# A change to a kernel

A Trainium2 kernel in Tile. Each change is traced through the code before it is run; then its result is given, and at the end why.

## The reference

~~~python
import numpy as np
def setup_inputs():
    m, k, n = 4096, 4096, 4096
    return {
        "a": np.random.randn(m, k).astype(np.float32),
        "b": np.random.randn(k, n).astype(np.float32),
        "alpha": np.float32(0.01),
    }
def reference(a: np.ndarray, b: np.ndarray, alpha: np.float32) -> np.ndarray:
    x = np.matmul(a, b)
    return np.where(x > 0, x, alpha * x)
import numpy as _np_drawn
_drawn = setup_inputs
def setup_inputs():
    _np_drawn.random.seed(242238721)
    return _drawn()
~~~

## The kernel

This version passes the check below. Parts that the changes do not touch are left out, as marked.

~~~python
from contextlib import ExitStack
import concourse.bass as bass
import concourse.tile as tile
from concourse import mybir
from concourse._compat import with_exitstack
from concourse.masks import make_identity
P = 128
DT = mybir.dt.float16
BF16 = mybir.dt.bfloat16
FP32 = mybir.dt.float32
U32 = mybir.dt.uint32
SQUARE = mybir.ActivationFunctionType.Square
I32 = mybir.dt.int32
ADD = mybir.AluOpType.add
SUB = mybir.AluOpType.subtract
MULT = mybir.AluOpType.mult
MAX = mybir.AluOpType.max
MIN = mybir.AluOpType.min
LE = mybir.AluOpType.is_le
GE = mybir.AluOpType.is_ge
X = mybir.AxisListType.X
XY = mybir.AxisListType.XY
KC = 8
KW = KC * P
KU = 4
RUNS = [2, 1]
NT = 512
MT = 4
RM = MT * P
TURNS = [[0], [0, 1], [1, 2, 3], [2, 3]]
CACHED = 2
LAST = 1
OTHERS = (0, 3)
KEPT_T = {CACHED: 1, 0: 2, 3: 2}
KEPT_IN = {(LAST, 0): 0, (LAST, 1): 0, (0, 0): 1, (0, 1): 1, (3, 0): 1, (3, 1): 0}
EVEN = 4.0
GREATEST = 1e7
LEAST = 1.0
# ... lines 39 to 46 left out
):
    nc = tc.nc
    M, K = a.shape
# ... lines 50 to 52 left out
    G = M // (2 * RM)
    J = N // (2 * NT)
    small_pool = ctx.enter_context(tc.tile_pool(name="small", bufs=1))
    a_pool = ctx.enter_context(tc.tile_pool(name="ablk", bufs=2))
    x_pool = ctx.enter_context(tc.tile_pool(name="x", bufs=3))
    b_pool = ctx.enter_context(tc.tile_pool(name="bblk", bufs=2))
    a16_pool = ctx.enter_context(tc.tile_pool(name="a16", bufs=3))
    c_pool = ctx.enter_context(tc.tile_pool(name="c", bufs=2))
    dram_pool = ctx.enter_context(tc.tile_pool(name="kept", bufs=1, space=bass.MemoryType.DRAM))
    psum_pool = ctx.enter_context(tc.tile_pool(name="psum", bufs=1, space=bass.MemoryType.PSUM))
    ident = small_pool.tile([P, P], DT, name="ident")
    make_identity(nc, ident)
    ctx.enter_context(tc.manual_schedule())
    w = small_pool.tile([P, NT], DT, name="w")
    nc.vector.memset(w, 0.0)
    x = small_pool.tile([P, 8], FP32, name="x")
    nc.vector.memset(x, 0.0)
    b_two = [x_pool.tile([P, KC // 2, 2 * NT], FP32, name="b_in", tag="x") for _ in range(2)]
    b_in = [b_two[c // 4][:, c % 4, :] for c in range(KC)]
    a_in = x_pool.tile([P, MT, KW], FP32, name="a_in", tag="x")
# ... lines 73 to 80 left out
    wp = psum_pool.tile([P, NT], FP32, name="wp", tag="ps3")
    for _ in range(11):
        nc.tensor.matmul(wp, w[:, :P], w, start=True, stop=True)
    at = {}
    bt = {}
    def new_a(g, h, u):
        if (g, h, u) not in at:
            tag = f"a{h + 1}{u // 2 + 1}"
            at[g, h, u] = a_pool.tile([P, KC // 2, RM, 2], DT, name=tag, tag=tag)
        return at[g, h, u]
    def new_b(j, u, nt):
        if (j, u, nt) not in bt:
            tag = f"b{u // 2 + 1}{nt + 1}"
            bt[j, u, nt] = b_pool.tile([P, KC, NT], DT, name=tag, tag=tag)
        return bt[j, u, nt]
    def load_a(row, k0, kw, tiles, to, dt=DT):
        kc = kw // P
        held = []
        def fetch():
            a16 = a16_pool.tile([P, 4 * tiles, kw // 4], dt, name="a16")
            for q in range(4):
                src = a[row:row + tiles * P, k0 + q * kw // 4:k0 + (q + 1) * kw // 4]
                nc.gpsimd.dma_start(a16[32 * q:32 * q + 32], src.rearrange("(g i) w -> i g w", i=32))
            held.append(a16)
        def turn(t0=0, t1=tiles):
            parts = to(t0, t1)
            n = kc // 2 // len(parts)
            src = (held[0][:, 4 * t0:4 * t1, :].rearrange("p g w -> p (g w)").bitcast(U32)
                   .rearrange("p (g j c) -> p g c j", j=32, c=kc // 2))
            for i, part in enumerate(parts):
                nc.vector.transpose(
                    part.rearrange("p c m e -> p c (m e)").bitcast(U32)
                    .rearrange("p c (g i) -> p g c i", i=32),
                    src[:, :, i * n:(i + 1) * n, :],
                )
        turn.held = held
        return fetch, turn
    def pieces_a(g, h, u, urgent=False):
        if u >= 2 or g:
            return [whole_half(g, h, mt, u // 2) for mt in range(MT) if u % 2 == 0]
        tiles = 2 * RUNS[u]
        kw = KW // RUNS[u]
        def piece(mt, tiles, r):
            def to(t0, t1):
                rows = slice((mt + t0) * P, (mt + t1) * P)
                return [new_a(g, h, u)[:, r * kw // P // 2:(r + 1) * kw // P // 2, rows, :]]
            row = ((g * 2 + h) * MT + mt) * P
            return load_a(row, u * KW + r * kw, kw, tiles, to)
        pieces = [piece(mt, tiles, r) for mt in range(0, MT, tiles) for r in range(RUNS[u])]
        if urgent:
            pieces[:1] = [piece(mt, 2, 0) for mt in range(0, MT, 2)]
        return pieces
    def whole_half(g, h, mt, half):
        def to(t0, t1):
            rows = slice((mt + t0) * P, (mt + t1) * P)
            return [new_a(g, h, 2 * half + k)[:, :, rows, :] for k in range(2)]
        return load_a(((g * 2 + h) * MT + mt) * P, half * 2 * KW, 2 * KW, 1, to)
    def rows_of(mat, u, c, wide, whole):
        if u >= 2 or whole:
            per = 2 * KC
            k0 = u // 2 * 2 * KW
            c += u % 2 * KC
        else:
            per = KC // RUNS[u]
            k0 = u * KW + c // per * per * P
        return mat[k0:k0 + per * P, :].rearrange("(p c) n -> p c n", p=P)[:, c % per:c % per + wide, :]
    def b_rows(j, u, c, wide, nt=None, whole=False):
        n0 = j * 2 * NT + (nt or 0) * NT
        return rows_of(b[:, n0:n0 + (2 * NT if nt is None else NT)], u, c, wide, whole)
    def load_b(j, u, c, wide, nt):
        nc.gpsimd.dma_start(new_b(j, u, nt)[:, c:c + wide, :], b_rows(j, u, c, wide, nt))
    def place(g, h, mt, j, nt):
        row = ((g * 2 + h) * MT + mt) * P
        col = (j * 2 + nt) * NT
        return out[row:row + P, col:col + NT]
    def places(g, h, mt, j, nt):
        row = ((g * 2 + h) * MT + mt) * P
        col = (j * 2 + nt) * NT
        return out[row:row + 2 * P, col:col + NT].rearrange("(m p) n -> p m n", p=P)
    def a_cols(t, c, mt):
        return t[:, c // 2, mt * P:(mt + 1) * P, c % 2]
    def new_bank(i):
        return psum_pool.tile([P, NT], FP32, name="ps", tag=f"ps{i}")
    stats = small_pool.tile([P, 3, 2, 16], FP32, name="stats")
# ... lines 165 to 167 left out
    class Measure:
        def __init__(self, which, parts, pairs, room=None):
            self.which, self.parts, self.pairs, self.room = which, parts, pairs, room
            self.held = []
        def place(self, n):
            if self.room is not None:
                return self.room[n] if isinstance(self.room, list) else self.room[:, n]
            return a16_pool.tile([P, 2048], BF16, name="sq", tag="a16")
        def square(self, n):
            to = self.place(n)
            nc.scalar.activation(to, self.parts[n], SQUARE)
            self.held.append(to)
        def begin(self):
            for n in range(3):
                self.square(n)
        def end(self):
            total, *more = self.held[:3]
            nc.vector.tensor_add(total, total, more[0])
            if len(self.held) == 3:
                self.square(3)
            nc.vector.tensor_add(total, total, more[1])
            nc.vector.tensor_add(total, total, self.held[3])
            fold(self.which, total, self.place(2), self.pairs)
    def fold(which, total, turned, pairs, weight=1.0):
# ... lines 192 to 197 left out
        r = small_pool.tile([P, 16], FP32, name="r")
# ... lines 199 to 206 left out
        for n, op in enumerate((MAX, MIN, ADD)):
            nc.vector.tensor_tensor(stats[:, n, which], stats[:, n, which], r, op)
    def halves(t):
        t = t.rearrange("p x y -> p (x y)") if len(t.shape) == 3 else t.rearrange("p c m e -> p (c m e)")
        return [t[:, :2048], t[:, 2048:]]
    def mm(ps, h, u, mt, nt, c, first, last):
        nc.tensor.matmul(
            ps, a_cols(at[0, h, u], c, mt), bt[0, u, nt][:, c, :],
            start=first, stop=last,
        )
    steps = [
        (t // 2, t % 2, u, i == 0, i == len(turn) - 1)
        for t, turn in enumerate(TURNS)
        for i, u in enumerate(turn)
    ]
# ... lines 222 to 225 left out
    for i, (_, h, u, _, _) in enumerate(steps):
        made = pieces_a(0, h, u, i == 1) if i else []
        more = []
# ... lines 229 to 231 left out
        seen.add(u)
        new.append(bool(more))
        brought = [fetch for fetch, _ in made]
        ahead_of_a = 2 if i == 4 else 0
        fetches.append(brought[:3] + more[:ahead_of_a] + brought[3:] + more[ahead_of_a:])
        turns.append([turn for _, turn in made])
    part = {}
    stores = []
    def leaky(t):
        nc.vector.scalar_tensor_tensor(t, t, alpha, t, op0=MULT, op1=MAX if alpha <= 1 else MIN)
    def spill(t, h, mt, banks):
        for nt in range(2):
            kept = part[h][:, mt, nt * NT:(nt + 1) * NT]
            if t == 0:
                if nt:
                    nc.vector.tensor_copy(kept, banks[mt, nt])
                else:
                    nc.scalar.copy(kept, banks[mt, nt])
            else:
                nc.vector.tensor_add(kept, banks[mt, nt], kept)
    def leave_first(h, mt):
        kept = part[h][:, mt, :]
        leaky(kept)
        row = (h * MT + mt) * P
        if h == 0:
            nc.sync.dma_start(out[row:row + P, :2 * NT], kept)
        else:
            stores.append((out[row:row + P, :2 * NT], kept))
    runs = RUNS[0]
    rw = per * P
    a_rounded = a_pool.tile([P, MT, KW], DT, name="a_rounded", tag="a22")
    order = [("b", 0), ("a", 0, 0, 1), ("a", 1, 0, 1), ("a", 2, 0, 1), ("a", 3, 0, 1)]
    order += [("b", 1), ("b", 2), ("a", 0, 1, 2), ("b", 3), ("a", 2, 1, 1), ("a", 3, 1, 1)]
    order += [("b", c) for c in range(4, KC)]
    for what, i, *more in order:
        if what == "a":
            r, tiles = more
            k = slice(r * rw, (r + 1) * rw)
            src = a[i * P:(i + tiles) * P, k].rearrange("(t p) k -> p t k", p=P)
            if (i, r) != (0, 0):
                nc.sync.dma_start(a_in[:, i:i + tiles, k], src)
        elif i:
            nc.sync.dma_start(b_in[i], b_rows(0, 0, i, 1)[:, 0, :])
    a0 = new_a(0, 0, 0)
    both = []
    def round_a(i, r, tiles):
        k = slice(r * rw, (r + 1) * rw)
        nc.vector.tensor_copy(a_rounded[:, i:i + tiles, k], a_in[:, i:i + tiles, k])
    def turn_a(i, r, tiles):
        k = slice(r * rw, (r + 1) * rw)
        shared = r and tiles == 1
        if shared and i == MT - 1:
            turned = both.pop()
        else:
            tag = "ps7" if r else f"ps{4 + i}"
            turned = psum_pool.tile([P, per, 2 if r else 1, P], DT, name="turned", tag=tag)
        if shared and i < MT - 1:
            both.append(turned)
        cols = a_rounded[:, :, k].rearrange("m t (p c) -> m t c p", c=per)
# ... lines 291 to 299 left out
        copy = nc.vector.tensor_copy if r else nc.scalar.copy
        copy(to, turned)
    def round_b(i):
        for nt, copy in ((0, nc.scalar.copy), (1, nc.vector.tensor_copy)):
            copy(new_b(0, 0, nt)[:, i, :], b_in[i][:, nt * NT:(nt + 1) * NT])
    there = {"a": [], "b": []}
    waiting = []
    late = []
    banks = {}
    open_bank = {"late": False}
    def mm0(mt, c, nt, stop=False):
        if (mt, nt) == (MT - 1, 1) and not open_bank["late"]:
            late.append(c)
            return
        started = (mt, nt) in banks
        if not started:
            banks[mt, nt] = new_bank(2 * mt + nt)
        mm(banks[mt, nt], 0, 0, mt, nt, c, not started, stop)
    def work(keep=0):
        now = waiting[:len(waiting) - keep]
        del waiting[:len(now)]
        for nt in range(2):
            for mt, c in now:
                mm0(mt, c, nt)
    def ahead(n):
        return next(m for m in range(len(order) - n) if order[n + 1 + m][0] == "b")
    round_a(*order[1][1:])
    for n, (what, i, *more) in enumerate(order):
        if what == "a":
            r, tiles = more
            if n > 1:
                round_a(i, r, tiles)
            turn_a(i, r, tiles)
            work(2 if r and ahead(n) else 0)
            there["a"] += [(i + t, r) for t in range(tiles)]
            waiting += [(i + t, c) for t in range(tiles) for c in there["b"] if c // per == r]
        else:
            round_b(i)
            work()
            there["b"].append(i)
            waiting += [(mt, i) for mt, r in there["a"] if i // per == r]
            if n < len(order) - 1:
                work(2 if ahead(n) else 1)
        if (what, i) == ("b", 3):
            nc.gpsimd.tensor_copy(x[:, :1], new_b(0, 0, 0)[:, 3, :1])
        if (what, i) == ("a", MT - 1) and more[0]:
            open_bank["late"] = True
            for c in late:
                mm0(MT - 1, c, 1)
    room = x_pool.tile([P, 4, KC // 2 * RM], BF16, name="room", tag="x")
    part[0] = x_pool.tile([P, MT, 2 * NT], FP32, name="part", tag="x")
    for fetch in fetches[1]:
        fetch()
    for nt in range(2):
        for mt, c in waiting:
            mm0(mt, c, nt, stop=c == KC - 1)
    turns[1][0](0, 1)
    for mt in range(MT):
        spill(0, 0, mt, banks)
        if mt == 0:
            turns[1][0](1, 2)
    turns[1][1]()
    turns[1][2]()
    for fetch in fetches[2]:
        fetch()
    c_rooms = [c_pool.tile([P, 2048], BF16, name="sq", tag=f"c{n % 2}") for n in range(4)]
    first_columns = [
        Measure(1, halves(bt[0, 0, nt]) + halves(bt[0, 1, nt]), False, places)
        for nt, places in enumerate((room, c_rooms))]
    for i in range(1, len(steps)):
        t, h, u, first, last = steps[i]
        head = 0 if not new[i] else KC // 2 if last else KC
        groups = [([(mt, c) for c in range(head) for mt in range(MT)], None)]
        if i == 4:
            groups[0][0].sort(key=lambda x: (x[1] // 2, x[0] == MT - 1))
        if i == 1:
            head = KC // RUNS[u]
            groups = [([(mt, c) for mt in range(MT) for c in range(head)], None)]
        groups += [([(mt, c) for c in range(head, KC)], mt if last else None) for mt in range(MT)]
        following = turns[i + 1] if i + 1 < len(steps) else []
        where = [0, 3] if len(following) < 4 else range(4)
        if i > 1 and i + 1 < len(steps):
            for fetch in fetches[i + 1]:
                fetch()
        if i == 5:
            for u, nt in ((u, nt) for u in range(2) for nt in range(2)):
                for c in range(0, KC, 4):
                    load_b(1, u, c, 4, nt)
        t, h, u, first, last = steps[i]
        if first:
            banks = {(mt, nt): new_bank(2 * mt + nt) for mt in range(MT) for nt in range(2)}
            if h not in part:
                part[h] = x_pool.tile([P, MT, 2 * NT], FP32, name="part", tag="x")
        for g, (todo, leaves) in enumerate(groups):
            for mt, c in todo:
                for nt in range(2):
                    mm(banks[mt, nt], h, u, mt, nt, c, first and c == 0, last and c == KC - 1)
            if i == 5 and g > 1:
                spill(t, h, leaves, banks)
            for piece, turn in enumerate(following):
                if where[piece] == g:
                    turn()
            if leaves is not None and (i != 5 or g == 1):
                spill(t, h, leaves, banks)
            if leaves is not None and t and i != 5:
                leave_first(h, leaves)
        if i == 3:
            for m in first_columns:
                m.begin()
        if i == 4:
            for m in first_columns:
                m.end()
        if i == 5:
            for mt in range(MT):
                leave_first(h, mt)
        if i == 5:
            first_measure = Measure(0, halves(at[0, 1, 0]) + halves(at[0, 1, 1]), True, room)
            first_measure.begin()
            last_columns = [
                Measure(1, halves(bt[0, 2, nt]) + halves(bt[0, 3, nt]), False, places)
                for nt, places in enumerate((room, c_rooms))]
            for n in range(4):
                last_columns[1].square(n)
        if i == 6:
            first_measure.end()
            for n in range(4):
                last_columns[0].square(n)
    last_columns[0].end()
    kept = dram_pool.tile([2, KU * KW, NT], DT, name="kept")
    kept_t = {(name, j): dram_pool.tile([2, P, KC * NT], DT, name=f"kept_{name}_{j}")
              for name in ("t3", "t2") for j in KEPT_T}
    kept_half = {j: dram_pool.tile([2, 2, P, KC * NT], DT, name=f"kept_half{j}") for j in (LAST, *OTHERS)}
    regions = [(0, j) for j in range(1, J)]
    regions += [(g, j) for g in range(1, G) for j in ([2, 0, 3, 1] if g < G - 1 else [2, 0, 1, 3])]
    def fetch_b(i, quads, ks):
        if i >= len(regions):
            return
        for half, nt in quads:
            for k in ks:
                fetch_unit(i, 2 * half + k, nt)
    def move_t(name, j, t, k, out, queue=nc.sync):
        ends = kept_t[name, j][k], t.rearrange("p c n -> p (c n)")
        queue.dma_start(*(ends if out else ends[::-1]))
    def fetch_unit(i, u, nt, later=False):
        g, j = regions[i]
        half = u // 2
        t = b_pool.tile([P, KC, NT], DT, name="b", tag=f"b{half + 1}{nt + 1}")
# ... lines 447 to 449 left out
        if g > KEPT_T.get(j, G) and (half, nt) == (0, 1):
            move_t("t3", j, t, u, False)
        elif g and j == CACHED:
            nc.sync.dma_start(t, rows_of(kept[nt], u, 0, KC, True))
        elif half and g > KEPT_IN.get((j, nt), G):
            nc.sync.dma_start(t.rearrange("p c n -> p (c n)"), kept_half[j][u - 2, nt])
# ... lines 456 to 464 left out
    whole_s = {}
    def a_sum(to, x0, x1, op):
        f = lambda t: t.rearrange("p c m e -> p (c m e)")
        nc.vector.tensor_tensor(f(to), f(x0), f(x1), op)
    def new_s(g, name):
        t = whole_s[g, name] = x_pool.tile([P, 2, KC // 2, RM, 2], DT, name=name, tag="x")
        for k in range(2):
            s[g, name, k] = t[:, k]
        return t
    def sum_a(g, name):
        blk = lambda h, half, k: at[g, h, 2 * half + k]
        if name != "s3" and (g, name, 0) not in s:
            new_s(g, name)
        for k in range(2):
            if name == "s1":
                a_sum(s[g, "s1", k], blk(1, 0, k), blk(1, 1, k), ADD)
            elif name == "s2":
                a_sum(s[g, "s2", k], s[g, "s1", k], blk(0, 0, k), SUB)
            elif name == "s3":
                s[g, "s3", k] = blk(1, 0, k)
                a_sum(s[g, "s3", k], blk(0, 0, k), blk(1, 0, k), SUB)
            else:
                a_sum(s[g, "s4", k], blk(0, 1, k), s[g, "s2", k], SUB)
    def operand(g, name, k):
        if name[0] == "s":
            return s[g, name, k]
        return at[g, int(name[1]) - 1, 2 * (int(name[2]) - 1) + k]
    def b_sum(to, x0, x1, op):
        f = lambda t: t.rearrange("p c n -> p (c n)")
        nc.vector.tensor_tensor(f(to), f(x0), f(x1), op)
    def measure(i, which, x, y):
        if which:
            tiles = [have_b[i, 2 * x + k, y] for k in ((1, 0) if regions[i][0] else (0, 1))]
        else:
            tiles = [at[regions[i][0], x, 2 * y + k] for k in range(2)]
        parts = halves(tiles[0]) + halves(tiles[1])
        return Measure(which, parts, not which)
    junk = small_pool.tile([P, NT], BF16, name="junk")
    rows_made = []
    def square_rows(piece, n, to):
        for q in range(4):
            nc.scalar.activation(junk, piece[:, q, :], SQUARE, accum_out=to[:, 4 * n + q:4 * n + q + 1])
    def note_rows(but=0):
        while len(rows_made) > but:
            r = rows_made.pop(0)
            for n, op in enumerate((MAX, MIN, ADD)):
                nc.vector.tensor_tensor(stats[:, n, 0], stats[:, n, 0], r, op)
    def judge(line):
        ends = small_pool.tile([P, 3, 2], FP32, name="ends")
        for n, op in enumerate((MAX, MIN, ADD)):
            nc.vector.tensor_reduce(ends[:, n], stats[:, n], axis=X, op=op)
        lines = dram_pool.tile([P, 6], FP32, name="lines")
        nc.sync.dma_start(lines, ends.rearrange("p n w -> p (n w)"))
        nc.sync.dma_start(line, lines.rearrange("p k -> (p k)").rearrange("(o k) -> o k", o=1))
        yield
        by = line.rearrange("o (p n w) -> o n w p", n=3, w=2)
        most, least, total, ok, more = (
            small_pool.tile([1, 2], FP32, name=name) for name in ("most", "least", "total", "ok", "more"))
        for t, n, op in ((most, 0, MAX), (least, 1, MIN), (total, 2, ADD)):
            nc.vector.tensor_reduce(t, by[:, n], axis=X, op=op)
        nc.vector.tensor_scalar(more, least, EVEN, None, op0=MULT)
        nc.vector.tensor_tensor(ok, most, more, LE)
        for t, limit, op in ((most, GREATEST, LE), (least, LEAST, GE), (total, 1e30, LE)):
            nc.vector.tensor_scalar(more, t, limit, None, op0=op)
            nc.vector.tensor_tensor(ok, ok, more, MULT)
        good = small_pool.tile([1, 1], I32, name="good")
        nc.vector.tensor_tensor(good, ok[:, :1], ok[:, 1:], MULT)
        yield good
    A11, A12, A22 = (0, 0, 0), (0, 0, 1), (0, 1, 1)
    B11, B12, B21, B22 = ((1, half, nt) for half in range(2) for nt in range(2))
    EARLY = {
        (1, 3): [B11], (1, 1): [B11], (2, 3): [B21], (2, 1): [B12], (3, 1): [B21],
    }
    MEASURED = {
        (0, 1): (None, [B22], B12, B11), (0, 2): (B21, [B22, A22, A11], B12, A12),
        (3, 3): (B22, [], None, None),
    }
    PRODUCTS = [("a11", 0, 0), ("a12", 1, 0), ("s2", 0, 0), ("s3", 0, 1), ("s1", 0, 0), ("a22", 1, 0), ("s4", 1, 1)]
    HALF = NT // 2
    QUARTER = KC * HALF
    kept_s2 = dram_pool.tile([2, P, KC * RM], DT, name="kept_s2")
    kept_q = {name: dram_pool.tile([4, P, QUARTER], DT, name=f"kept_q{name}") for name in ("a22", "s4", "s1")}
    FIRST = {(2, 0), (2, 3), (3, 0), (3, 1), (3, 3)}
    kept_s3 = dram_pool.tile([P, QUARTER], DT, name="kept_s3")
    kept_x21 = {name: dram_pool.tile([P, QUARTER], DT, name=f"kept_x{name}") for name in ("a22", "s4")}
    side = 0
    def a_quarter(t):
        return t.rearrange("p (c m e) -> p c m e", m=HALF, e=2)
    def b_quarter(t):
        return t.rearrange("p (c n) -> p c n", n=HALF)
    def quarters_of_b(i, half, nt):
        return {(k, n): have_b[i, 2 * half + k, nt][:, :, n * HALF:(n + 1) * HALF]
                for k in range(2) for n in range(2)}
    def quarters_of_a(g, name):
        return {(h, k): operand(g, name, k)[:, :, h * HALF:(h + 1) * HALF, :] for h in range(2) for k in range(2)}
    def t3_of_b(y):
        nc.vector.tensor_tensor(y[0, 1], y[1, 1], y[0, 1], SUB)
    def sums_of_b(y, to, some=(2, 4, 1)):
        tt = nc.vector.tensor_tensor
        f = lambda n: b_quarter(to[n])
        if 2 in some:
            tt(f(2), y[0, 1], y[0, 0], ADD)
        if 4 in some:
            tt(f(4), y[1, 0], f(2), SUB)
        if 1 in some:
            tt(f(1), y[1, 1], f(2), SUB)
    def sums_of_a(g, name, room, some=(1, 2, 3, 4), made=None):
        x = {key: q.rearrange("p c m e -> p c (m e)") for key, q in quarters_of_a(g, name).items()}
        made = {} if made is None else made
        def make(n, x0, x1, op):
            if n not in some:
                return
            made[n] = room(n)
            f = lambda t: made[t].rearrange("p (c m) -> p c m", m=2 * HALF) if isinstance(t, int) else x[t]
            nc.vector.tensor_tensor(f(n), f(x0), f(x1), op)
            nc.sync.dma_start(kept_q[name][n - 1], made[n])
        make(1, (1, 0), (1, 1), ADD)
        make(2, 1, (0, 0), SUB)
        make(3, (0, 0), (1, 0), SUB)
        make(4, (0, 1), 2, SUB)
    def x21(g, name):
        return operand(g, name, 0)[:, :, HALF:, :]
    def by_chunk(t):
        return t.rearrange("p c m e -> p c (m e)") if len(t.shape) == 4 else t.rearrange("p (c m) -> p c m", m=2 * HALF)
    def keep_x21(g, name):
        if g < G - 1:
            nc.sync.dma_start(by_chunk(kept_x21[name]), by_chunk(x21(g, name)))
    def load_x21(g, name):
        if g:
            for c in range(KC // 2):
                nc.sync.dma_start(by_chunk(x21(g, name))[:, c], by_chunk(kept_x21[name])[:, c])
    def sums_of_s3(g, some, room=None):
        x = {key: by_chunk(q) for key, q in quarters_of_a(g, "s3").items()}
        rooms = s3_rooms(g)
        sx = {n: by_chunk(room) for n, room in rooms.items()}
        for n in some:
            if n == 4:
                sx[4] = by_chunk(room)
            x0, x1, op = {1: (x[1, 0], x[1, 1], ADD), 2: (sx[1], x[0, 0], SUB),
                          3: (x[0, 0], x[1, 0], SUB), 4: (x[0, 1], sx[2], SUB)}[n]
            nc.vector.tensor_tensor(sx[n], x0, x1, op)
            if n == 4:
                nc.sync.dma_start(kept_s3, room)
    def s3_rooms(g):
        return {1: x21(g, "a22"), 2: x21(g, "s4"), 3: x21(g, "s3")}
    def load_sums(name, to, which, queue=nc.sync):
        for n in which:
            queue.dma_start(to[n], kept_q[name][n - 1])
    def quarter_product(xq, yq, to, first=False, by_row=False, banks=1):
        order = [(c, m) for c in range(KC) for m in range(2)]
        if by_row:
            order = [(c, m) for m in range(2) for c in range(KC)]
        for c, m in order:
            rows = slice(m * P, (m + 1) * P)
            nc.tensor.matmul(
                to[m], xq[:, c // 2, rows, c % 2], yq[:, c, :],
                start=first and c == 0 and m < banks, stop=c == KC - 1, skip_group_check=True,
            )
    def into(bank):
        return [bank[:, m * HALF:(m + 1) * HALF] for m in range(2)]
    def pair(bank):
        return bank.rearrange("p (m n) -> p m n", m=2)
    def new_a16(_=None):
        return a16_pool.tile([P, QUARTER], DT, name="q16", tag="a16")
    def load_s2(g, k, later=False):
        t = s[g, "s2", k]
        if later:
            nc.vector.memset(t[:, 0, :1, :1], 0.0)
        nc.sync.dma_start(t.rearrange("p c m e -> p (c m e)"), kept_s2[k])
    def keep_s2(g):
        for k in range(2):
            nc.sync.dma_start(kept_s2[k], s[g, "s2", k].rearrange("p c m e -> p (c m e)"))
    def next_a(g, h, half):
        made = [p for k in range(2) for p in pieces_a(g, h, 2 * half + k)]
        return made
    in_quarters = False
    Y, Z = [4, 5, 6, 7], [0, 1, 2, 3]
    for i, (g, j) in enumerate(regions):
        ks = (1, 0) if in_quarters else (0, 1)
        late_s2 = in_quarters
        final = i == len(regions) - 1
        turning = i + 1 < len(regions) and regions[i + 1][0] != g
        B = lambda half, nt, k: have_b[i, 2 * half + k, nt]
        in_first = (g, j) in FIRST
        if in_first:
            shared_bank = Z[1]
            Y, Z = [Z[2], Z[3], Y[0], Z[0]], [Y[1], Y[2], Z[1], Y[3]]
        else:
            Y, Z = Z, Y
        def keep_half(nt, behind=False):
            for k in ks if KEPT_IN.get((j, nt)) == g else ():
                t = B(1, nt, k).rearrange("p c n -> p (c n)")
                if behind:
                    nc.vector.tensor_copy(t[:, :1], t[:, :1])
                nc.sync.dma_start(kept_half[j][k, nt], t)
        def product(n, banks, first):
            name, half, nt = PRODUCTS[n]
            if in_first:
                for k in ks:
                    for q in (0, 1, 3, 2):
                        for c in range(KC):
                            for m, to in enumerate(into(banks[q])):
                                nc.tensor.matmul(
                                    to, a_cols(operand(g, name, k), c, q // 2 * 2 + m),
                                    B(half, nt, k)[:, c, q % 2 * HALF:(q % 2 + 1) * HALF],
                                    start=False, stop=(k, c) == (ks[-1], KC - 1), skip_group_check=True,
                                )
                return
            ks_here = (0, 1) if n == 0 and second_of_group else ks
            todo = [(k, c) for k in ks_here for c in range(KC)]
            order = [(mt, k, c) for k, c in todo for mt in range(MT)]
            if n == 0 or n == 2 and in_fourth:
                order[-16:] = [(mt, k, c) for mt in range(MT) for k, c in todo[-4:]]
            elif n == 1:
                order[:16] = [(mt, k, c) for mt in range(MT) for k, c in todo[:4]]
            if n == 0 and late_s2:
                order = [(mt, k, c) for k in ks_here for mts in ((0, 1), (2, 3)) for c in range(KC) for mt in mts]
            for mt, k, c in order:
                t = operand(g, name, k)
                nc.tensor.matmul(
                    banks[mt], a_cols(t, c, mt), B(half, nt, k)[:, c, :],
                    start=first and (k, c) == todo[0], stop=(k, c) == todo[-1], skip_group_check=not first,
                )
        def new_c(side):
            pairs = [c_pool.tile([P, 2, NT], FP32, name="c", tag=f"c{side}") for _ in range(2)]
            return pairs, [pairs[mt // 2][:, mt % 2, :] for mt in range(MT)]
        def onto(y, r, n):
            if in_first:
                return into(y[2 * r + n])
            return [y[2 * r + m][:, n * HALF:(n + 1) * HALF] for m in range(2)]
        def pieces(pairs, banks):
            if in_first:
                return [(pairs[q // 2][:, :, q % 2 * HALF:(q % 2 + 1) * HALF], pair(banks[q])) for q in range(4)]
            return [(pairs[mt // 2][:, mt % 2, :], banks[mt]) for mt in range(MT)]
        def keep(banks, side):
            pairs, kept = new_c(side)
            for to, bank in pieces(pairs, banks):
                nc.scalar.copy(to, bank)
            return pairs, kept
        def add_pieces(pairs, banks):
            for to, bank in pieces(pairs, banks):
                nc.vector.tensor_add(to, bank, to)
        def fourth_in_quarters(banks, tq, sx):
# ... lines 708 to 724 left out
            return pairs, kept, [(block(r, n), pair(bank)) for r, n, bank in (
                (0, 0, fourth), (0, 1, other), (0, 1, third), (1, 0, one), (1, 1, one))]
        def fourth_by_seeds(banks, tq, sx, sq, late, pairs):
            b = quarters_of_b(i, 0, 1)
            x = quarters_of_a(g, "s3")
# ... lines 730 to 752 left out
        def fifth_in_quarters(y, banks, tq, sx, pairs, between):
# ... lines 754 to 757 left out
            onto_y = lambda r, n: onto(y, r, n)
            def copied(r, n, bank):
                room = pairs[r][:, :, n * HALF:(n + 1) * HALF]
                nc.scalar.copy(room, pair(bank))
                return room
            def more(r, n, room):
                if in_first:
                    nc.vector.tensor_add(pair(y[2 * r + n]), pair(y[2 * r + n]), room)
                    return
                for m, to in enumerate(onto_y(r, n)):
                    nc.vector.tensor_add(to, to, room[:, m])
# ... lines 769 to 790 left out
            for m in range(2):
                to = pair(y[2 + m])
                nc.vector.tensor_add(to, to, last[:, m].unsqueeze(1).to_broadcast([P, 2, HALF]))
        def sixth_in_quarters(pairs, banks, v_pairs, v, y, tq, sq):
            b = quarters_of_b(i, 1, 0)
            x = quarters_of_a(g, "a22")
# ... lines 797 to 801 left out
            def more(r, n, t):
                block = pairs[r][:, :, n * HALF:(n + 1) * HALF]
                nc.vector.tensor_add(block, pair(t), block)
            def following(n, room=None):
                next_s[n] = new_a16() if room is None else room
                load_sums("s4", next_s, (n,), nc.scalar)
# ... lines 808 to 836 left out
            return next_t, next_s
        def seventh_in_quarters(y, one, other, tq, sq, between):
            pairs, kept = new_c(side)
            b = quarters_of_b(i, 1, 1)
# ... lines 841 to 864 left out
        def nothing():
            while True:
                yield
        def for_the_first(tq, sq, first_t, first_s):
            y1 = quarters_of_b(i + 1, 0, 0)
            x1 = {key: by_chunk(q) for key, q in quarters_of_a(g, "a11").items()}
# ... lines 871 to 889 left out
            yield
        def first_in_quarters(y, shared, z, tq, sq):
            room = new_c(side)[0][1][:, :, :HALF]
            b = quarters_of_b(i, 0, 0)
# ... lines 894 to 914 left out
            for to, bank in ((3, chain), (1, other), (2, third)):
                nc.scalar.copy(z[to], bank)
        def seventh_at_the_end(y, one, other, tq, sq, one_more, apart):
            pairs, kept = new_c(side)
            b = quarters_of_b(i, 1, 1)
# ... lines 920 to 927 left out
            nc.scalar.copy(ends[1], of_y(3, 0))
            def more(mt, n, bank):
                nc.vector.tensor_add(part(kept[mt], n), bank, part(kept[mt], n))
            quarter_product(x[0, 0], b[0, 0], ones, True, banks=2)
# ... lines 932 to 956 left out
            for mt in (2, 3):
                more(mt, 0, ends[mt - 2])
                leaky(part(kept[mt], 0))
            return even, [(place(g, 0, mt, j, 1), kept[mt]) for mt in range(MT)]
        def add(acc, banks):
            for to, bank in zip(acc, banks):
                nc.vector.tensor_add(to, bank, to)
        def add_v():
            for to, more in zip(u2_pairs, v_pairs):
                f = lambda t: t.rearrange("p m n -> p (m n)")
                nc.vector.tensor_add(f(to), f(to), f(more))
        def leave(pairs, h, nt, some=(0, 1)):
            for r, t in enumerate(pairs):
                if r not in some:
                    continue
                leaky(t.rearrange("p m n -> p (m n)"))
                nc.sync.dma_start(places(g, h, 2 * r, j, nt), t)
        if i == 0:
            for u, nt in ((2, 0), (2, 1), (3, 0), (3, 1)):
                fetch_unit(0, u, nt)
            for to, kept_part in stores:
                nc.gpsimd.dma_start(to, kept_part)
            sum_a(g, "s1")
            sum_a(g, "s2")
        coming = {}
        if turning:
            for h in range(2):
                for half in range(2):
                    coming[h, half] = next_a(g + 1, h, half)
        def fetch_a(h, half, n):
            if n == 0:
                coming["rows", h, half] = small_pool.tile([P, 16], FP32, name="rows", tag=f"rows{half}")
            coming[h, half][n][0]()
        def square_a(h, half, n):
            square_rows(coming[h, half][n][1].held[0], n, coming["rows", h, half])
            if n == MT - 1:
                rows_made.append(coming["rows", h, half])
        def turn_a_in(h, half, n):
            coming[h, half][n][1]()
            square_a(h, half, n)
        def bring_a(h, half, some=range(MT)):
            if turning:
                for n in some:
                    fetch_a(h, half, n)
                    turn_a_in(h, half, n)
        y = [new_bank(Y[mt]) for mt in range(MT)]
        z = [None if in_first and mt == 2 else new_bank(Z[mt]) for mt in range(MT)]
        middle, late_ones, fifth, sixth = MEASURED.get((g, j), (None, [], None, None))
        middle = middle and measure(i, *middle)
        late_ones = [measure(i, *x) for x in late_ones]
        first_of_group = i == 0 or regions[i - 1][0] != g
        in_quarters = g > 0 and not turning
        in_fourth = in_quarters and not first_of_group
        next_first = not final and regions[i + 1] in FIRST
        second_of_group = in_fourth and regions[i - 2][0] != g
        early = [measure(i, *block) for block in EARLY.get((g, j), [])]
        have_t2 = g > KEPT_T.get(j, G)
        at_once, afterwards = ([], early) if in_first or have_t2 else (early[:1], early[1:])
        for m in at_once:
            m.begin()
        if first_of_group and g:
            keep_s2(g)
        if in_first:
            shared = new_bank(shared_bank)
            first_in_quarters(y, shared, z, first_t, first_s)
            new_s(g, "s2")
            load_s2(g, ks[0])
        else:
            product(0, y, True)
        if second_of_group:
            sums_of_s3(g, (2,))
        for m in at_once:
            m.end()
        if not in_first:
            for mt in range(MT):
                nc.scalar.copy(z[mt], y[mt])
        if second_of_group:
            sums_of_a(g, "s1", new_a16)
        if have_t2:
            for k in ks:
                t = have_b[i, k, 0] = b_pool.tile([P, KC, NT], DT, name="b", tag="b11")
                move_t("t2", j, t, k, False, nc.scalar)
        for m in afterwards:
            m.begin()
            if have_t2:
                m.end()
        if middle:
            middle.begin()
        for k in ks:
            if have_t2:
                if late_s2:
                    load_s2(g, ks[1], True)
                break
            b_sum(B(0, 1, k), B(1, 1, k), B(0, 1, k), SUB)
            if late_s2 and k == ks[0]:
                load_s2(g, ks[1], True)
            b_sum(B(0, 0, k), B(0, 1, k), B(0, 0, k), ADD)
            if g == KEPT_T.get(j):
                move_t("t3", j, B(0, 1, k), k, True)
                move_t("t2", j, B(0, 0, k), k, True)
        if middle:
            middle.end()
        if i == 0:
            last_columns[1].end()
        for m in [] if have_t2 else afterwards:
            m.end()
        if final:
            judged = judge(a16_pool.tile([1, P * 6], FP32, name="line", tag="a16"))
            next(judged)
        keep_half(0, not g)
        note_rows()
        if first_of_group:
            sum_a(g, "s3")
            if g:
                sum_a(g, "s4")
        bring_a(0, 0, range(1 if g else 4))
        product(1, z, False)
        if turning and g:
            b_sum(B(1, 0, ks[0]), B(1, 0, ks[0]), B(0, 0, ks[0]), SUB)
            t3_of_b(quarters_of_b(i, 0, 1))
            bring_a(0, 0, [1, 2])
        u1_pairs, _ = keep(z, side)
        if in_fourth:
            s5 = {n: new_a16() for n in (4, 2, 1)}
            load_sums("s1", s5, (4, 2, 1))
        leave(u1_pairs, 0, 0)
        if g:
# ... lines 1084 to 1104 left out
        if g:
            t = x_pool.tile([P, 4, QUARTER], DT, name="q", tag="x")
# ... lines 1107 to 1138 left out
        def s3_fourth(room):
            if second_of_group:
                sums_of_s3(g, (4,), room)
            else:
                nc.sync.dma_start(room, kept_s3)
# ... lines 1144 to 1286 left out
        side = 1 - side
    back = dram_pool.tile([MT, P, NT], FP32, name="back")
    about_to_leave = 2 * regions[-1][0], 2 * regions[-1][1] + 1
    with tc.If(even == 0):
        for m in range(M // RM):
            a_blocks = []
            for u in range(KU):
                t = a_pool.tile([P, KC // 2, RM, 2], BF16, name="a", tag=f"a{u // 2 + 1}{m % 2 + 1}")
# ... lines 1295 to 1300 left out
            for n in range(N // NT):
                banks = [new_bank(n % 2 * 4 + mt) for mt in range(MT)]
                cols = slice(n * NT, (n + 1) * NT)
                for u in range(KU):
                    t = b_pool.tile([P, KC, NT], BF16, name="b", tag=f"b{u // 2 + 1}{n % 2 + 1}")
# ... lines 1306 to 1313 left out
                for mt in range(MT):
                    t = c_pool.tile([P, 2, NT], FP32, name="c", tag=f"c{side}")[:, 0]
# ... lines 1316 to 1324 left out
_INS = ['a', 'b', 'alpha']
_OUTS = [((4096, 4096), 'float32')]
_NUMBERS = {'alpha': 0.009999999776482582}
def kernel(**inputs):
# ... lines 1329 to 1335 left out
    for name in _INS:
# ... lines 1337 to 1343 left out
        args.append(nc.dram_tensor(f"in_{name}_dram", a.shape, _mybir.dt.from_np(a.dtype), kind="ExternalInput").ap())
    for i, (shape, dtype) in enumerate(_OUTS):
        dt = _mybir.dt.from_np(_np.dtype(dtype))
        args.append(nc.dram_tensor(f"out_{i}_dram", shape, dt, kind="ExternalOutput").ap())
# ... lines 1348 to 1353 left out
~~~

## The check

Each version is built for the chip and then run in the instruction-level simulator with its race detector on. The run must end, and the outputs must be finite and agree with the reference within bounds. A version can fail by a data race, a semaphore race, a deadlock, NaN or inf, wrong values, a read of memory that it has not written, or a refusal by the build. The simulator fills memory that was never written with NaN and refuses most reads of bytes that still belong to an earlier tile. Tile gives a tile its slot at its first write; tiles of one tag take their slots in the order in which the code first writes them, while other ready work may be reordered; a deadlock over slots is found when the kernel is built. The race detector takes semaphore waits and drains, with what follows from them, as order. Queue order serves between TensorE's matmuls and transposes, except in the row-tile case below; on another engine it does not order a compute instruction's write after an earlier compute instruction's read, whatever the distance. It also counts as data races, when nothing orders them, two engines on one PSUM bank and 32-partition quadrant, reads included; two matmuls from different row tiles of one tiling mode into one bank and quadrant; and two Pool instructions in which different Q7 cores both read or both write the same 16 partitions, the cores being counted from each operand's start partition. A wait on an engine's compute instruction covers its earlier compute instructions. Most reads of SBUF or PSUM bytes last written under another tensor's name are refused, padding included.

## Change 1, to the kernel above

~~~diff
--- before.py
+++ after.py
@@ -253,10 +253,7 @@
         kept = part[h][:, mt, :]
         leaky(kept)
         row = (h * MT + mt) * P
-        if h == 0:
-            nc.sync.dma_start(out[row:row + P, :2 * NT], kept)
-        else:
-            stores.append((out[row:row + P, :2 * NT], kept))
+        nc.sync.dma_start(out[row:row + P, :2 * NT], kept)
     runs = RUNS[0]
     rw = per * P
     a_rounded = a_pool.tile([P, MT, KW], DT, name="a_rounded", tag="a22")
@@ -346,7 +343,7 @@
             open_bank["late"] = True
             for c in late:
                 mm0(MT - 1, c, 1)
-    room = x_pool.tile([P, 4, KC // 2 * RM], BF16, name="room", tag="x")
+    room = x_pool.tile([P, 4, KC // 2 * RM], DT, name="room", tag="x")
     part[0] = x_pool.tile([P, MT, 2 * NT], FP32, name="part", tag="x")
     for fetch in fetches[1]:
         fetch()
@@ -365,8 +362,14 @@
     c_rooms = [c_pool.tile([P, 2048], BF16, name="sq", tag=f"c{n % 2}") for n in range(4)]
     first_columns = [
         Measure(1, halves(bt[0, 0, nt]) + halves(bt[0, 1, nt]), False, places)
-        for nt, places in enumerate((room, c_rooms))]
-    for i in range(1, len(steps)):
+        for nt, places in enumerate(([room[:, n].bitcast(BF16) for n in range(4)], c_rooms))]
+    HALF = NT // 2
+    QUARTER = KC * HALF
+    last_turn = len(TURNS[-1])
+    t_of_b21 = {n: room[:, n - 1] for n in range(1, 5)}
+    def quarters_of_first(nt):
+        return {(k, n): bt[0, 2 + k, nt][:, :, n * HALF:(n + 1) * HALF] for k in range(2) for n in range(2)}
+    for i in range(1, len(steps) - last_turn):
         t, h, u, first, last = steps[i]
         head = 0 if not new[i] else KC // 2 if last else KC
         groups = [([(mt, c) for c in range(head) for mt in range(MT)], None)]
@@ -394,7 +397,7 @@
             for mt, c in todo:
                 for nt in range(2):
                     mm(banks[mt, nt], h, u, mt, nt, c, first and c == 0, last and c == KC - 1)
-            if i == 5 and g > 1:
+            if i == 5 and 1 < g < MT:
                 spill(t, h, leaves, banks)
             for piece, turn in enumerate(following):
                 if where[piece] == g:
@@ -409,22 +412,11 @@
         if i == 4:
             for m in first_columns:
                 m.end()
-        if i == 5:
-            for mt in range(MT):
-                leave_first(h, mt)
-        if i == 5:
-            first_measure = Measure(0, halves(at[0, 1, 0]) + halves(at[0, 1, 1]), True, room)
-            first_measure.begin()
-            last_columns = [
-                Measure(1, halves(bt[0, 2, nt]) + halves(bt[0, 3, nt]), False, places)
-                for nt, places in enumerate((room, c_rooms))]
-            for n in range(4):
-                last_columns[1].square(n)
-        if i == 6:
-            first_measure.end()
-            for n in range(4):
-                last_columns[0].square(n)
-    last_columns[0].end()
+            q = quarters_of_first(0)
+            f = lambda n: t_of_b21[n].rearrange("p (c n) -> p c n", n=HALF)
+            nc.vector.tensor_tensor(f(3), q[1, 1], q[0, 1], SUB)
+            nc.vector.tensor_tensor(f(2), f(3), q[0, 0], ADD)
+            nc.vector.tensor_tensor(f(4), q[1, 0], f(2), SUB)
     kept = dram_pool.tile([2, KU * KW, NT], DT, name="kept")
     kept_t = {(name, j): dram_pool.tile([2, P, KC * NT], DT, name=f"kept_{name}_{j}")
               for name in ("t3", "t2") for j in KEPT_T}
@@ -533,15 +525,14 @@
     A11, A12, A22 = (0, 0, 0), (0, 0, 1), (0, 1, 1)
     B11, B12, B21, B22 = ((1, half, nt) for half in range(2) for nt in range(2))
     EARLY = {
-        (1, 3): [B11], (1, 1): [B11], (2, 3): [B21], (2, 1): [B12], (3, 1): [B21],
+        (1, 0): [B21], (1, 3): [B11], (1, 1): [B11], (2, 3): [B21], (2, 1): [B12], (3, 1): [B21],
     }
+    IN_C = (3, 0)
     MEASURED = {
         (0, 1): (None, [B22], B12, B11), (0, 2): (B21, [B22, A22, A11], B12, A12),
         (3, 3): (B22, [], None, None),
     }
     PRODUCTS = [("a11", 0, 0), ("a12", 1, 0), ("s2", 0, 0), ("s3", 0, 1), ("s1", 0, 0), ("a22", 1, 0), ("s4", 1, 1)]
-    HALF = NT // 2
-    QUARTER = KC * HALF
     kept_s2 = dram_pool.tile([2, P, KC * RM], DT, name="kept_s2")
     kept_q = {name: dram_pool.tile([4, P, QUARTER], DT, name=f"kept_q{name}") for name in ("a22", "s4", "s1")}
     FIRST = {(2, 0), (2, 3), (3, 0), (3, 1), (3, 3)}
@@ -568,7 +559,7 @@
             tt(f(4), y[1, 0], f(2), SUB)
         if 1 in some:
             tt(f(1), y[1, 1], f(2), SUB)
-    def sums_of_a(g, name, room, some=(1, 2, 3, 4), made=None):
+    def sums_of_a(g, name, room, ahead_of_4=None, some=(1, 2, 3, 4), made=None):
         x = {key: q.rearrange("p c m e -> p c (m e)") for key, q in quarters_of_a(g, name).items()}
         made = {} if made is None else made
         def make(n, x0, x1, op):
@@ -581,6 +572,8 @@
         make(1, (1, 0), (1, 1), ADD)
         make(2, 1, (0, 0), SUB)
         make(3, (0, 0), (1, 0), SUB)
+        if ahead_of_4:
+            ahead_of_4()
         make(4, (0, 1), 2, SUB)
     def x21(g, name):
         return operand(g, name, 0)[:, :, HALF:, :]
@@ -637,8 +630,81 @@
     def next_a(g, h, half):
         made = [p for k in range(2) for p in pieces_a(g, h, 2 * half + k)]
         return made
+    def leave_in_quarters():
+        x = quarters_of_a(0, "a22")
+        xf = {key: by_chunk(q) for key, q in x.items()}
+        sums = {n: c_pool.tile([P, QUARTER], DT, name="sums", tag=f"c{n % 2}") for n in range(1, 5)}
+        sx = lambda n: a_quarter(sums[n])
+        fx = lambda n: by_chunk(sums[n])
+        b = [quarters_of_first(nt) for nt in range(2)]
+        t_of_b22 = {}
+        tt = nc.vector.tensor_tensor
+        def t(nt, n):
+            if (nt, n) == (1, 3):
+                return b[1][0, 1]
+            return b_quarter(t_of_b22[n] if nt else t_of_b21[n])
+        def new_t(n, x0, x1, op):
+            t_of_b22[n] = new_a16()
+            tt(t(1, n), x0, x1, op)
+        def more(nt, r, n, bank):
+            cols = slice(nt * NT + n * HALF, nt * NT + (n + 1) * HALF)
+            block = part[1][:, 2 * r:2 * r + 2, cols]
+            nc.vector.tensor_add(block, pair(bank), block)
+        chain, one, other, shared, fourth = [new_bank(0), new_bank(2)], [new_bank(1), new_bank(3)], [], [], []
+        for nt in range(2):
+            quarter_product(x[0, 0], b[nt][0, 0], into(chain[nt]), True)
+            nc.scalar.copy(one[nt], chain[nt])
+        for nt in range(2):
+            quarter_product(x[0, 1], b[nt][1, 0], into(one[nt]))
+        fourth.append(new_bank(4))
+        quarter_product(x[1, 1], t(0, 4), into(fourth[0]), True)
+        tt(fx(1), xf[1, 0], xf[1, 1], ADD)
+        tt(fx(2), fx(1), xf[0, 0], SUB)
+        more(0, 0, 0, one[0])
+        tt(t(0, 1), b[0][1, 1], t(0, 2), SUB)
+        quarter_product(sx(2), t(0, 2), into(chain[0]))
+        other.append(new_bank(5))
+        nc.scalar.copy(other[0], chain[0])
+        shared.append(new_bank(1))
+        quarter_product(sx(1), t(0, 1), into(shared[0]), True)
+        tt(fx(3), xf[0, 0], xf[1, 0], SUB)
+        quarter_product(sx(3), t(0, 3), into(chain[0]))
+        tt(fx(4), xf[0, 1], fx(2), SUB)
+        quarter_product(sx(4), b[0][1, 1], into(other[0]))
+        tt(t(1, 3), b[1][1, 1], b[1][0, 1], SUB)
+        new_t(2, t(1, 3), b[1][0, 0], ADD)
+        quarter_product(sx(2), t(1, 2), into(chain[1]))
+        spill(2, 0, MT - 1, banks)
+        other.append(new_bank(6))
+        nc.scalar.copy(other[1], chain[1])
+        new_t(1, b[1][1, 1], t(1, 2), SUB)
+        shared.append(new_bank(7))
+        quarter_product(sx(1), t(1, 1), into(shared[1]), True)
+        more(1, 0, 0, one[1])
+        fourth.append(new_bank(3))
+        quarter_product(sx(3), t(1, 3), into(chain[1]))
+        nc.scalar.copy(fourth[1], chain[1])
+        quarter_product(sx(4), b[1][1, 1], into(other[1]))
+        new_t(4, b[1][1, 0], t(1, 2), SUB)
+        quarter_product(x[1, 1], t(1, 4), into(fourth[1]))
+        for nt in range(2):
+            more(nt, 1, 1, chain[nt])
+            for r in (1, 0):
+                more(nt, r, 1, shared[nt])
+            if nt == 0:
+                more(nt, 1, 0, chain[nt])
+            more(nt, 0, 1, other[nt])
+            more(nt, 1, 0, fourth[nt])
+            if nt == 0:
+                for mt in range(MT):
+                    leave_first(0, mt)
+        for mt in range(MT):
+            leaky(part[1][:, mt, :])
+            row = (MT + mt) * P
+            stores.append((out[row:row + P, :2 * NT], part[1][:, mt, :]))
+    leave_in_quarters()
     in_quarters = False
-    Y, Z = [4, 5, 6, 7], [0, 1, 2, 3]
+    Y, Z = [2, 3, 6, 7], [0, 1, 4, 5]
     for i, (g, j) in enumerate(regions):
         ks = (1, 0) if in_quarters else (0, 1)
         late_s2 = in_quarters
@@ -978,6 +1044,8 @@
                 nc.gpsimd.dma_start(to, kept_part)
             sum_a(g, "s1")
             sum_a(g, "s2")
+            first_measure = Measure(0, halves(at[0, 1, 0]) + halves(at[0, 1, 1]), True)
+            first_measure.begin()
         coming = {}
         if turning:
             for h in range(2):
@@ -1025,17 +1093,25 @@
             product(0, y, True)
         if second_of_group:
             sums_of_s3(g, (2,))
-        for m in at_once:
+        for m in [] if second_of_group else at_once:
             m.end()
         if not in_first:
             for mt in range(MT):
                 nc.scalar.copy(z[mt], y[mt])
-        if second_of_group:
-            sums_of_a(g, "s1", new_a16)
         if have_t2:
             for k in ks:
                 t = have_b[i, k, 0] = b_pool.tile([P, KC, NT], DT, name="b", tag="b11")
                 move_t("t2", j, t, k, False, nc.scalar)
+        in_c = (g, j) == IN_C
+        ahead = at_once[0].end if at_once and second_of_group else None
+        if in_c:
+            m = measure(i, *B22)
+            m.room = [c_pool.tile([P, 2048], BF16, name="sq", tag=f"c{n}") for n in (side, side, 1 - side, 1 - side)]
+            for n in range(4):
+                m.square(n)
+            ahead = m.end
+        if second_of_group:
+            sums_of_a(g, "s1", new_a16, ahead)
         for m in afterwards:
             m.begin()
             if have_t2:
@@ -1057,7 +1133,7 @@
         if middle:
             middle.end()
         if i == 0:
-            last_columns[1].end()
+            first_measure.end()
         for m in [] if have_t2 else afterwards:
             m.end()
         if final:
~~~

### Trace

**Step 1. The hunks.**
- `leave_first` always stores on sync; the `h == 0` branch goes.
- `room` becomes fp16, 4×2048; `first_columns` gets bf16 views of it as a list.
- `HALF`, `QUARTER`, `t_of_b21` and `quarters_of_first` are added early; the loop becomes `range(1, len(steps) - last_turn)`.
- At i == 5, the g == 4 spill, the `leave_first` calls, `first_measure` and `last_columns` go. At i == 4, three B sums go into `room`.
- `EARLY` gains `(1, 0): [B21]`; `IN_C = (3, 0)` is new; the constants move.
- `sums_of_a` gains `ahead_of_4` as its fourth positional parameter, called before `make(4, ...)`.
- `leave_in_quarters` is new: tags c0, c1 and a16, all eight banks, `part[1]`. Y and Z get a new assignment.
- Region 0: `first_measure` uses a16 tiles.
- Region body: a second-of-group region skips `m.end()` after the first product, and `sums_of_a(g, "s1", new_a16, ahead)` calls it inside. For (3, 0), B22 is measured in c tiles.

**Step 2. The shortened loop.** TURNS yields eight steps; the last two are (1,1,2) and (1,1,3). The loop now runs i = 1..5. At i = 5, `fetches[6]` and `turns[6]` are still issued, and they bring both halves of a22 through `whole_half`. `pieces_a(0,1,3)` is empty because `u % 2` is 1, and u = 3 of B was new at step 5, so dropping steps 6 and 7 drops no load.

**Step 3. Are the B sums at i == 4 reading loaded data?** They read `bt[0,2,0]` and `bt[0,3,0]`. The fetches for step 5 are issued at the top of i = 4, before the sums. `fetches[5]` has no A pieces, so those DMAs wait on no a16 slot. `room` is the same tensor under both dtypes, and the measures' `end()` comes before the sums. This closes.

**Step 4. Banks in `leave_in_quarters`.** The step 5 banks are 2·mt+nt. The spills of mt 0, 1 and 2 free banks 0..5 inside the loop. `spill(2, 0, MT - 1, banks)` reads 6 and 7 before `new_bank(6)` and `new_bank(7)` are written. `one[0]` in bank 1 is read by `more(0,0,0,one[0])` before `shared[0]` takes bank 1; `one[1]` in bank 3 is read before `fourth[1]` takes it. `chain` stays in 0 and 2, `fourth[0]` in 4, `other[0]` in 5. No tag is taken while its older tile has a later use.

**Step 5. Written bits.** `one`, `other` and `fourth[1]` are seeded by `nc.scalar.copy` and then accumulated without start. The Trainium skill's PSUM page says ScalarE leaves the bits alone and a matmul adds where they are set. Banks 1, 3, 5 and 6 had 512-column matmuls before, so their bits are set. With `first=True` only m = 0, c = 0 starts; it clears the bank, and m = 1 then overwrites. Sound.

**Step 6. Algebra.** For nt = 0, with X and B quarters: t3 = B22−B12, t2 = t3+B11, t4 = B21−t2, t1 = B22−t2. The chain goes P1, then +S2·t2, then +S3·t3. `other` is P1+S2t2+S4B22. Block (0,1) receives `other` and `shared`; (1,1) chain and shared; (1,0) chain and fourth; (0,0) P1+X12B21. These are the Winograd outputs. For nt = 1, `fourth[1]` is seeded from the chain, and the `if nt == 0` guard skips the second addition. The in-place t(1,3) overwrites B12, which has no other later use. This holds.

**Step 7. Slots of x, c and a16 in the opening.** The four `sums` alternate c1, c0, c1, c0, after the `c_rooms` were last read at i = 4. `t_of_b22` takes three a16 tiles (2, 1, 4), which fits bufs=3 once the A pieces are turned. `first_measure` then takes three; up to its `end()` at i == 0 no other a16 tile appears: no early, no middle, and g is 0. Its `end()` comes before `sum_a(g, "s3")` overwrites `at[0,1,0]`. Closes.

**Step 8. The new EARLY entry, region (1, 0).** G = J = 4, so regions are (0,1), (0,2), (0,3), (1,2), (1,0), and so on. At i = 4: `first_of_group` is false since regions[3] is (1,2); `turning` is false; `in_quarters` and `in_fourth` are true; regions[2][0] is 0, so `second_of_group` is true. (1,0) is not in FIRST, and `have_t2` is 1 > 2, false. So `at_once` holds the B21 measure.

`measure` returns `Measure(which, parts, not which)`, whose room is None, so `place` gives `a16_pool.tile(..., tag="a16")`. `m.begin()` squares three parts, first-writing three a16 tiles. The pool is `tile_pool(name="a16", bufs=3)`: the tag is full.

**Step 9. When is one released?** Their readers are the `tensor_add` lines of `end()`. Formerly `end()` followed the product at once; now `for m in [] if second_of_group else at_once` skips it. Next comes `sums_of_a(g, "s1", new_a16, ahead)`. `make(1, ...)` does `made[n] = room(n)`, a fourth tile of tag a16, and writes it by `nc.vector.tensor_tensor`. Only after makes 1, 2 and 3 does `ahead_of_4()` run `end()`.

Could a slot come free otherwise? All three squares are read only in `end()`: `total` by all adds and by `fold`, `more[0]` by the first, `more[1]` by the second. Those adds are vector instructions behind `make(1)` in code order, under `manual_schedule`. `make(1)` waits for a slot; the slot waits for an add behind it. Even without the vector queue, tiles of one tag are first written in code order, and the adds stand after `make(1)`. The cycle is closed on every schedule.

**Step 10. Is the (3, 0) case alike?** There EARLY has no entry, and the measure uses four c tiles through `m.room`, with `place(2)` reusing one. It holds no a16 tile, so the pattern works there; only (1, 0) keeps its squares in a16.

**Step 11. Remaining places.** The positional insertion in `sums_of_a` would matter to callers in the lines left out, and those are not judged. The region's Y and Z are again eight distinct banks.

**Step 12. Weighing.** The opening product, its banks and its algebra hold. The certain fault is region (1, 0): three live squares fill the a16 tag, and `make(1)` needs a fourth slot before the adds that would free one. Slot cycles are found when the kernel is built, ahead of any simulated value or race. The forecast is a deadlock.

Verdict before the run: it deadlocks (chance of passing: 5 in 100).

### Result

The version deadlocked.

~~~text
DeadlockException: Deadlock detected!
Tile b_4331 (needed by I-4332, InstDMACopy from kernel.py::450) is waiting for a slot of tag 'b11' of pool 'bblk' (bufs=2); all of that tag's slots are held by b_3748, b_3751.
Tile q16_3987 (needed by I-3988, InstTensorTensor from kernel.py::570) is waiting for a slot of tag 'a16' of pool 'a16' (bufs=3); all of that tag's slots are held by sq_3912, sq_3914, sq_3916.
If the tiles on a line above must be live at the same time, raise bufs= for their tag or give some of them another tag.
  line 1424, in kernel: with _tile.TileContext(nc) as tc:
~~~

## Why change 1 failed

Another version passed the same check. Against the failing version:

~~~diff
--- before.py
+++ after.py
@@ -1093,7 +1093,7 @@
             product(0, y, True)
         if second_of_group:
             sums_of_s3(g, (2,))
-        for m in [] if second_of_group else at_once:
+        for m in at_once:
             m.end()
         if not in_first:
             for mt in range(MT):
@@ -1103,15 +1103,14 @@
                 t = have_b[i, k, 0] = b_pool.tile([P, KC, NT], DT, name="b", tag="b11")
                 move_t("t2", j, t, k, False, nc.scalar)
         in_c = (g, j) == IN_C
-        ahead = at_once[0].end if at_once and second_of_group else None
         if in_c:
             m = measure(i, *B22)
             m.room = [c_pool.tile([P, 2048], BF16, name="sq", tag=f"c{n}") for n in (side, side, 1 - side, 1 - side)]
             for n in range(4):
                 m.square(n)
-            ahead = m.end
         if second_of_group:
-            sums_of_a(g, "s1", new_a16, ahead)
+            in_other = lambda n: c_pool.tile([P, QUARTER], DT, name="sums", tag=f"c{1 - side}") if n == 4 else new_a16()
+            sums_of_a(g, "s1", in_other if g == 1 else new_a16, m.end if in_c else None)
         for m in afterwards:
             m.begin()
             if have_t2:
~~~

Region (1, 0) is the second of its group, and its new `EARLY` entry makes `at_once` hold a B21 measure with `room` None. `m.begin()` writes three squares into tag a16, which has `bufs=3`. `for m in [] if second_of_group else at_once` then skips `m.end()`, the only reader of those squares. `sums_of_a(g, "s1", new_a16, ahead)` asks for a fourth a16 tile in `make(1, ...)`, while `end` runs only at `ahead_of_4()`, after three makes. The make waits for a slot, and the adds that would free one stand behind it in the order fixed by `manual_schedule`.

The numbers agree if tiles and instructions share one counter. Squares sq_3912, sq_3914 and sq_3916 end at instruction 3917. Then 64 matmuls, one `sums_of_s3` subtraction and four scalar copies lead to q16_3987, the output of `make(1)`. The b11 line is likely a consequence, a later fetch stuck behind the same stop (not run).

The repair calls `m.end()` for all of `at_once` after the product and `sums_of_s3`, ahead of `sums_of_a`, and drops the `ahead` hook for them. This cures the cycle. Sending sum 4 to a c tile when `g == 1` comes after the failing point and does not by itself remove it. The deciding rule, that a slot frees only when its tile's readers are done, shows in the message and the code.

On a chip. The build stops while the instructions are being ordered, so no program exists and nothing reaches a chip.

The trace in hindsight. The forecast was right, and steps 8 and 9 decided it: three squares live, `end()` deferred, a fourth tile wanted by `make(1)`. One clause in step 9 is false: "Even without the vector queue, tiles of one tag are first written in code order, and the adds stand after `make(1)`". First-write order binds only tiles still to be placed; the adds write `total`, which already has its slot, so that rule alone would not hold them back. The order under `manual_schedule` does, as the step's preceding sentences argue. The result confirms the three holders and the waiting tile. Step 3 leans on left-out lines for which B fetches belong to step 5. No second fault was named, and the other version's pass agrees with the opening steps it keeps.

To carry over. When a change defers the reads that free a tag's tiles into a later helper, count the tiles of that tag whose reads are deferred, together with those first written between the old place and the new one, against `bufs`, separately for each region whose flags select that path.
